# A change to a kernel

A Trainium2 kernel in raw Bass. Each change is traced through the code before it is run; then its result is given, and at the end why.

## The inputs

From the reference program:

~~~python
D_MODEL = 1024
BATCH = 1
SEQ = 256
DEPTH = 2
CHUNK = 64
PLE_DIM = 256
RMS_EPS = 1e-6
LRU_WIDTH = D_MODEL // 2
LRU_BLOCKS = 8
LRU_BLOCK = LRU_WIDTH // LRU_BLOCKS
CONV_WIDTH = 4
LRU_C = 8.0
ATT_HEADS = 8
ATT_HEAD_DIM = 64
ATT_WIDTH = ATT_HEADS * ATT_HEAD_DIM
IDX_HEADS = 8
IDX_DIM = 64
MAX_TOP_K = 256
Q_BLOCK = 128
N_BUCKETS = 32
MAX_DISTANCE = 128
EV_SPLIT = (LRU_WIDTH, LRU_WIDTH, ATT_WIDTH, ATT_WIDTH, ATT_WIDTH, IDX_HEADS * IDX_DIM, IDX_DIM, IDX_HEADS)
EV_IN = LRU_WIDTH * 2 + ATT_WIDTH * 3 + IDX_HEADS * IDX_DIM + IDX_DIM + IDX_HEADS
EV_OUT = LRU_WIDTH + ATT_WIDTH
RET_HEADS = 8
RET_QK_DIM = D_MODEL // RET_HEADS
RET_V_DIM = 2 * D_MODEL // RET_HEADS
RET_QK_WIDTH = RET_HEADS * RET_QK_DIM
RET_V_WIDTH = RET_HEADS * RET_V_DIM
OD_SPLIT = (RET_QK_WIDTH, RET_QK_WIDTH, RET_V_WIDTH, RET_V_WIDTH)
OD_IN = 2 * RET_QK_WIDTH + 2 * RET_V_WIDTH
ROPE_BASE = 10000.0
GN_EPS = 1e-5
N_GROUPS = 4
EXPERTS_PER_GROUP = 8
TOP_K_EXPERTS = 2
~~~

The reference program's inputs, by name, type and shape:

~~~text
x: float32 [1, 256, 1024]
p: float32 [2, 1, 256, 256]
rel_bias: float32 [32, 8]
mix_norm_g: float32 [2, 1024]
ffn_norm_g: float32 [2, 1024]
ple_norm_g: float32 [2, 1024]
ev_w_in: float32 [1, 1024, 3144]
ev_conv_w: float32 [1, 4, 512]
ev_conv_b: float32 [1, 512]
ev_lru_wa: float32 [1, 8, 64, 64]
ev_lru_ba: float32 [1, 512]
ev_lru_wx: float32 [1, 8, 64, 64]
ev_lru_bx: float32 [1, 512]
ev_lru_lambda: float32 [1, 512]
ev_q_norm_g: float32 [1, 64]
ev_k_norm_g: float32 [1, 64]
ev_w_out: float32 [1, 1024, 1024]
od_w_in: float32 [1, 1024, 6144]
od_gn_g: float32 [1, 2048]
od_w_out: float32 [1, 2048, 1024]
moe_w_group: float32 [2, 1024, 4]
moe_w_expert: float32 [2, 1024, 32]
moe_w_gate: float32 [2, 32, 1024, 512]
moe_w_up: float32 [2, 32, 1024, 512]
moe_w_down: float32 [2, 32, 512, 1024]
ple_w_up: float32 [2, 256, 1024]
ple_w_gate: float32 [2, 1024, 1024]
~~~

## The kernel

This version passes the check below. Parts that the changes do not touch are left out, as marked.

~~~python
from contextlib import ExitStack
import concourse.bass as bass
from concourse import mybir
ALU = mybir.AluOpType
ACT = mybir.ActivationFunctionType
F32 = mybir.dt.float32
I32 = mybir.dt.int32
BF16 = mybir.dt.bfloat16
AX = mybir.AxisListType.X
ds = bass.ds
P = 128
D = 1024
KD = D // P
S = 256
NT = S // P
BLK = 512
SLOT = KD * BLK
RING = 6
NSLOT = 10
# ... lines 20 to 28 left out
NE = 32
# ... lines 30 to 35 left out
TOK = 32
UNITS = S // TOK
QUARTERS = 4
QD = D // QUARTERS
# ... lines 40 to 43 left out
BANKS = 8
# ... lines 45 to 50 left out
class Loads:
    def __init__(self):
        even = [("iq", 0), ("q", 1), ("xa", 2), ("k", 3), ("ga", 4), ("v", 5), ("out0", 0), ("out1", 1)]
        odd = [("gate0_0", 7), ("gate0_1", 9), ("rq0", 0), ("rq1", 1), ("rk0", 2), ("rk1", 3), ("rv0", 4), ("rv1", 5),
# ... lines 55 to 57 left out
        self.at, self.turn, used = {}, {}, [0] * (NSLOT + 1)
        for name, slot in sum(self.plain, [("up0", NSLOT), ("up1", NSLOT)]):
            used[slot] += not name.startswith("gate")
            self.at[name], self.turn[name] = slot, used[slot]
# ... lines 62 to 65 left out
def ring_turn(kind, e):
    return e % DEPTH if kind != GATE or e < DEPTH else (e - 1) % DEPTH
def earlier(l, kind, j):
    apart = DEPTH if kind == GATE else LAST
# ... lines 70 to 75 stand in the diff
GATE_LAG, BACK_LAG = 2, 4
HEAD_STEPS = NH + BACK_LAG
def pe_jobs():
    jobs = []
# ... lines 80 to 86 stand in the diff
    jobs += ["kn0", "kn1", "xa0", "xa1"] + [f"logit{t}_{c}" for t in range(NT) for c in range(4)]
    jobs += ["ga0", "ga1"] + [f"lru{m}" for m in range(4)] + ["v0"]
    jobs += ["probT00_0", "probT10_0", "probT11_0", "v1", "probT00_1", "probT10_1", "probT11_1", "pv0", "pv1"]
    jobs += [f"out_{t}{n}" for t in range(2) for n in range(2)] + ["gain0"]
    jobs += moe(0) + after(0) + first_tile
    jobs += ["rq0_0", "rq1_0", "mixT1_10", "mixT1_11", "rq0_1", "rq1_1"]
    jobs += [f"rq0T_{t}" for t in range(NT)]
    for m, w in enumerate(SEVEN):
# ... lines 95 to 105 left out
    jobs += moe(1) + after(1)
    return jobs
def banks_of(jobs):
    fixed = {}
    for l in range(2):
        fixed |= {f"up{l}_00": 1, f"up{l}_01": 3, f"up{l}_10": 2, f"up{l}_11": 7, f"count{l}": 4, f"route{l}_0": 6 + l,
                  f"route{l}_1": 7 - l, f"ffnT{l}_00": 4, f"ffnT{l}_01": 7 - l, f"ffnT{l}_10": 0, f"ffnT{l}_11": 5}
        fixed |= {f"{w}_{i}": 4 * (1 - m % 2) + "abcd".index(i[0]) for m, w in enumerate(SEVEN) for i in PRODUCTS}
# ... lines 114 to 120 stand in the diff
        if name in fixed:
            b = fixed[name]
        elif name in LAST_BANKS:
            b = bank[LAST_BANKS[name]]
# ... lines 125 to 128 left out
        bank[name], turn[name] = b, used[b]
    return bank, turn
def trunk(nc, x, ple_norm_g, ev_w_in, ev_w_out, od_w_in, od_w_out, moe_w_gate, moe_w_up, moe_w_down, ple_w_up,
          ple_w_gate, l_kept, l_bias, l_index, l_lru, l_route, l_p, c_rope, c_decay, out):
    loads = Loads()
    JOBS = pe_jobs()
    assert len(set(JOBS)) == len(JOBS)
    BANK, TURN = banks_of(JOBS)
    bias_scratch = nc.dram_tensor("bias_scratch", (NH, BLK), F32).ap()
    bias_copies = nc.dram_tensor("bias_copies", (P, NH * BLK), F32).ap()
    with ExitStack() as ctx:
        def sb(name, shape, dt=F32):
            return ctx.enter_context(nc.sbuf_tensor(name, shape, dt))
        def sem(name):
            return ctx.enter_context(nc.semaphore(name))
        big = sb("big", [P, TAIL])
        ring = big[:, 0:NSLOT * SLOT].rearrange("p (s n) -> p s n", s=NSLOT)
        arena = big[:, RING * SLOT:TAIL]
        h = sb("h", [P, NT, D])
        xn = sb("xn", [P, NT * D])
        xT = sb("xT", [P, KD, S])
# ... lines 150 to 152 left out
        ident, before, ones, headmean = (cmain[:, i * P:(i + 1) * P] for i in range(4))
# ... lines 154 to 179 left out
        ps = ctx.enter_context(nc.psum_tensor("ps", [P, BANKS, 512], F32))
        def view(off, *dims, base=arena):
            n = 1
            for d in dims:
                n *= d
            assert base is not arena or off + n <= 18720, off + n
            v = base[:, off:off + n]
            names = "abcd"[:len(dims)]
            if len(dims) == 1:
                return v
            return v.rearrange(f"p ({' '.join(names)}) -> p {' '.join(names)}", **dict(zip(names, dims)))
        xT2 = xT[:, :, :].rearrange("p k s -> p (k s)")
        lent = h[:, :, :].rearrange("p t d -> p (t d)").rearrange("p (k n) -> p k n", k=KD // 2)
        def held(i, k, cols):
            return big[:, i * SLOT:i * SLOT + k * cols].rearrange("p (k n) -> p k n", k=k)
        def slot(name, k, cols):
            return held(loads.at[name], k, cols)
# ... lines 197 to 215 left out
        v_t = view(0, NT, 512, base=xn)
        iqT = view(1024, 4, S, base=xn)
        ybT = view(0, 4, S, base=xT2)
# ... lines 219 to 227 left out
        rota = view(0, 2, 2, 512, base=xn)
        ro_start = 9216
        T2, T3, T4 = (view(ro_start + 1024 * i, HALF, VD) for i in range(3))
# ... lines 231 to 233 left out
        def out_quarters():
            return [held(loads.at[f"rout{2 + i}"], HALF, D)[:, :, BLK * j:BLK * j + BLK] for i in range(2) for j in range(2)]
        OS1, OS2, OS3, OS4 = (xT2[:, BLK * i:BLK * i + BLK].rearrange("p (k s) -> p k s", k=HALF) for i in range(4))
        OT2, OT3 = (view(SLOT + HALF * BLK * i, HALF, BLK) for i in range(2))
        OP1, OP5, OP7, OU2 = (view(o1, BLK) for o1 in (0, BLK, 4 * BLK, 5 * BLK))
        OA11, OA21, OA12, OA22 = (yT[2 + i][:, :, t * P:(t + 1) * P] for i in range(2) for t in range(NT))
        S1, S2, S3 = (view(17024 + 512 * i, HALF, P) for i in range(3))
# ... lines 241 to 247 stand in the diff
        o = NSLOT * SLOT - RING * SLOT
        pick = view(o, NT, TOK); o += 64
        xe = view(o, KD, TOK); o += 256
        apart = view(o, NT, TOK); o += 64
        share = view(o, NT, TOK); o += 64
        o = NSLOT * SLOT - RING * SLOT + BLK
# ... lines 254 to 258 left out
        yb = view(o, QD); o += 256
        landed = [sem(f"landed{i}") for i in range(NSLOT + 1)]
        weights_landed = [[sem(f"{w}_landed{j}") for w in ("gate", "up", "down")] for j in range(DEPTH)]
        spare_landed = sem("spare_landed")
        h_seeded, lent_landed = sem("h_seeded"), sem("lent_landed")
        gate_piece_landed = [sem(f"gate_piece_landed{i}") for i in range(4)]
# ... lines 265 to 267 left out
        bank_free = [sem(f"bank_free{i}") for i in range(BANKS)]
# ... lines 269 to 276 left out
        dve_step, act_step = sem("dve_step"), sem("act_step")
# ... lines 278 to 295 left out
        h_ready = sem("h_ready")
# ... lines 297 to 301 left out
        first_pick = sem("first_pick")
        weigh_begun, share_ready = sem("weigh_begun"), sem("share_ready")
        picked_full, gu_full, share_full, y_full = (sem("picked_full"), sem("gu_full"), sem("share_full"), sem("y_full"))
        tanh_done, share_taken, y_taken = sem("tanh_done"), sem("share_taken"), sem("y_taken")
# ... lines 306 to 313 stand in the diff
        sums_ready, tiles_ready, values_ready = sem("sums_ready"), sem("tiles_ready"), sem("values_ready")
        gn_ready, gn_root = sem("gn_ready"), sem("gn_root")
        gtanh_ready, gtanh_used, ret_y_ready = sem("gtanh_ready"), sem("gtanh_used"), sem("ret_y_ready")
        ro_ready = sem("ro_ready")
        def bank(name):
            return ps[:, BANK[name], :]
        def full(eng, name):
            eng.wait_ge(bank_full[BANK[name]], TURN[name])
        def emptied(name, ins):
            ins.then_inc(bank_free[BANK[name]], 1)
        def taken(eng, name):
            eng.wait_ge(bank_free[BANK[name]], TURN[name])
        def units(l, e):
            return UNITS * (NE * l + 1) + e * UNITS
        def pick_units(l, e):
            return UNITS * (NE + 1) * l + e * UNITS
        def done(l, e):
            return UNITS * NE * l + e * UNITS
# ... lines 332 to 337 left out
            def sync(self):
                self.eng.wait_ge(self.sem, self.n)
        def bc(ap, axis, shape):
            return ap.unsqueeze(axis).to_broadcast(shape)
        even = ev_w_in[0].rearrange("(k p) n -> p k n", p=P)
        oddw = od_w_in[0].rearrange("(k p) n -> p k n", p=P)
        COL = {"xa": 0, "ga": 512, "q": 1024, "k": 1536, "v": 2048, "iq": 2560}
        eg = [moe_w_gate[l].rearrange("e (p k) n -> p e k n", p=P) for l in range(2)]
# ... lines 346 to 352 stand in the diff
            RELEASE[f"rq{c}"], RELEASE[f"rk{c}"] = f"rq{c}_1", f"rk{c}_c2"
        def product_of(m, t):
            return rkraw[:, t, :] if m < 2 else rv[:, t, (m - 2) * 512:(m - 1) * 512]
        def quarters(m):
            w = held(loads.at[SEVEN[m]], KD, BLK)
            return [w[:, HALF * i:HALF * i + HALF, VD * j:VD * j + VD] for i in range(2) for j in range(2)]
# ... lines 359 to 361 left out
        def _(sync):
            def source(name):
                i = loads.at[name]
                if name in COL:
                    return held(i, KD, BLK), even[:, :, COL[name]:COL[name] + BLK]
                if name.startswith("out"):
                    k0 = 4 * int(name[3])
                    return held(i, 4, D), ev_w_out[0].rearrange("(k p) n -> p k n", p=P)[:, k0:k0 + 4, :]
                if name.startswith("up"):
                    return held(i, 2, D), ple_w_up[int(name[2])].rearrange("(k p) n -> p k n", p=P)
                if name.startswith("gate"):
                    k0 = 4 * int(name[6])
                    return held(i, 4, D), ple_w_gate[int(name[4])].rearrange("(k p) n -> p k n", p=P)[:, k0:k0 + 4, :]
                if name.startswith("rout"):
                    k0 = 4 * int(name[4])
                    return held(i, 4, D), od_w_out[0].rearrange("(k p) n -> p k n", p=P)[:, k0:k0 + 4, :]
                c0 = {"rq": 0, "rk": D, "rv": 2 * D, "rg": 4 * D}[name[:2]] + BLK * int(name[2])
# ... lines 379 to 385 left out
            def expert_read(l, kind, e):
                sync.wait_ge(y_full if kind == DOWN else gu_full, units(l, e) + UNITS)
# ... lines 388 to 431 left out
            for l in range(2):
                for name, _ in loads.plain[l][RING * (1 - l):]:
                    plain(name)
                for e in range(DEPTH):
                    for kind in range(3):
# ... lines 437 to 444 left out
                        elif i == RING + 1 and l == 0:
                            sync.wait_ge(block_read, BLOCK_READ["out0"])
                            sync.dma_start(held(SPARE, KD, BLK), eg[l][:, AHEAD[1], :, :]).then_inc(spare_landed, 16)
# ... lines 448 to 451 left out
                if l:
                    full(sync, "rout_10")
                    sync.wait_ge(out_parts_used, 1)
                    sync.dma_start(held(SPARE, KD, BLK), eg[l][:, AHEAD[1], :, :]).then_inc(spare_landed, 16)
                sync.wait_ge(h_seeded, QUARTERS * (l + 1))
                sync.dma_start(lent, eu[l][:, LENT[1], 0:KD // 2, :]).then_inc(lent_landed, 16)
                full(sync, f"up{l}_11")
# ... lines 459 to 462 left out
                sync.dma_start(held(EXPERT_SLOTS[l][0][UP], KD, BLK)[:, KD // 2:KD, :],
# ... lines 464 to 477 left out
                    last_halves(l, kind)
                for e in range(NE - DEPTH, NE):
                    for kind in range(3):
# ... lines 481 to 488 stand in the diff
            sync.wait_ge(stored, 32 * NT)
        @block.tensor
        def _(pe):
            next_job = [0]
            def begin(name):
                j = next_job[0]
                assert JOBS[j] == name, (JOBS[j], name)
                next_job[0] += 1
                if TURN[name] > 1:
                    pe.wait_ge(bank_free[BANK[name]], TURN[name] - 1)
                return bank(name)
            def end(name, ins):
                ins.then_inc(bank_full[BANK[name]], 1)
            def arrived(name):
                pe.wait_ge(landed[loads.at[name]], 16 * loads.turn[name])
                return name
            def transposes(name, sources, base=0):
                b = begin(name)
                for i, src in enumerate(sources):
                    ins = nc.tensor.transpose(b[:, i * P:(i + 1) * P], src, ident)
                end(name, ins)
            def features(names, w, rhs):
                for half, name in enumerate(names):
                    b = begin(name)
                    for i in range(2):
                        m = 2 * half + i
# ... lines 515 to 517 left out
                    end(name, ins)
            def tokens(names, w, first=0):
                for t, name in enumerate(names, first):
                    b = begin(name)
                    for k in range(KD):
                        ins = nc.tensor.matmul(b, xT[:, k, t * P:(t + 1) * P], w[:, k, :], start=k == 0,
                                               stop=k == KD - 1)
                    end(name, ins)
            def rows(name, lhs, blocks, kper, tiles=range(NT)):
                part = held_rows(name, tiles, kper)
                for i, blk in enumerate(blocks):
                    part(lhs, blk, i * kper, kper * len(blocks))
# ... lines 530 to 548 stand in the diff
                                end(job, ins)
                    if blk in BLOCK_READ:
                        ins.then_inc(block_read, 1)
                return part
            def gain_rows(l):
                b = begin(f"gain{l}")
                pe.wait_ge(dgain_ready, l + 1)
                for q in range(QUARTERS):
                    ins = nc.tensor.matmul(b[TOK * q:TOK * q + TOK, 0:QD], ones[:, 0:TOK], dgain[:, 2 * q:2 * q + 2, :],
                                           start=True, stop=True)
                end(f"gain{l}", ins)
            xn_t = xn[:, :].rearrange("p (t d) -> p t d", t=NT)
# ... lines 561 to 568 left out
            features(["iq0", "iq1"], slot(arrived("iq"), KD, BLK), xT)
            b = begin("ikw")
            pe.wait_ge(ikw_loaded, 16)
            for k in range(KD):
                ins = nc.tensor.matmul(b[0:HD + NH, 0:S], wikw[:, k, HD:HD + HD + NH], xT[:, k, :], start=k == 0,
# ... lines 574 to 659 left out
            for s in (gu_full, share_full, y_full):
                pe.sem_inc(s, UNITS)
            def moe(l):
# ... lines 663 to 681 left out
                def settled(b):
                    pe.wait_ge(bank_free[b], max(TURN[j] for j in JOBS[:next_job[0]] if BANK[j] == b))
# ... lines 684 to 760 left out
                def combine(by):
                    for t in range(NT):
                        for q in range(QUARTERS):
                            ins = nc.tensor.matmul(ps[:, q, t * QD:(t + 1) * QD], shareT[TOK * q:TOK * q + TOK, t * P:(t + 1) * P],
                                                   yb[TOK * q:TOK * q + TOK, :], start=False, stop=True,
                                                   skip_group_check=True)
                    ins.then_inc(combined, by)
                def step(e, n, j, peeled=None):
                    u, p = units(l, e), pick_units(l, e)
                    pe.wait_ge(xe_ready, u + UNITS)
                    gate_up(n, j, UNITS, peeled)
                    gather(p + 2 * UNITS, UNITS)
                    pe.wait_ge(share_ready, done(l, e) + UNITS)
                    turn_share(UNITS)
                    pe.wait_ge(hidT_ready, u + UNITS)
                    down(n, j, UNITS, peeled)
                    pe.wait_ge(share_taken, u + UNITS)
                    pe.wait_ge(y_taken, u + UNITS)
                    if peeled == 0:
                        pe.wait_ge(h_seeded, QUARTERS * (l + 1))
                    combine(UNITS)
                def chunks(e, n, j, peeled=None):
                    with pe.Fori(1, UNITS + 1) as c:
# ... lines 784 to 794 left out
                def experts(one):
                    for e in range(EARLY):
                        one(e, (e // DEPTH, e // DEPTH), e % DEPTH, e)
                    with pe.Fori(0, (LAST - EARLY) // DEPTH) as it:
                        for j in range(DEPTH):
                            one(it * DEPTH + EARLY + j, (it + (EARLY - 1 + j) // DEPTH, it + (EARLY + j) // DEPTH),
# ... lines 801 to 821 stand in the diff
                gather(None, UNITS)
                embed(1, 1, 1)
                for b in (5, 6):
                    settled(b)
                for q in range(1, QUARTERS):
                    begin(f"acc{l}_{q}")
                    pe.sem_inc(bank_full[BANK[f"acc{l}_{q}"]], 1)
                pe.wait_ge(info_ready, l + 1)
                count = pe.value_load(most[0:1, l:l + 1], min_val=0, max_val=S)
                at = next_job[0]
                pe.br_cond(count < TOK + 1, on_true=f"narrow{l}", on_false=f"wide{l}")
                with nc.body(f"narrow{l}", valid_engines=[pe.engine]):
                    experts(step)
                    onward = pe.mark_branch_hint_location()
                    after()
                    pe.br(f"combined{l}").branch_hint(onward)
                with nc.body(f"wide{l}", valid_engines=[pe.engine]):
                    next_job[0] = at
                    pe.wait_ge(h_seeded, QUARTERS * (l + 1))
                    experts(chunks)
                    after()
                    pe.br(f"combined{l}")
                nc.switch_bb(f"combined{l}")
            def first_rows(t):
                pe.wait_ge(xn_ready, NT * 2 + t + 1)
                for c in range(2):
                    transposes(f"mixT1_{t}{c}", [xn_t[:, t, k * P:(k + 1) * P] for k in range(4 * c, 4 * c + 4)])
# ... lines 849 to 861 left out
            def products(m):
                arrived(SEVEN[m])
                B11, T1, B21, B22 = quarters(m)
                operands = {"a": (A11, B11), "c": (S3, T3), "b": (S1, T1), "d": (S2, T2), "a2": (A12, B21), "b2": (S4, B22),
                            "c2": (A22, T4)}
                tiles = {"c": 1, "b": 2, "d": 3, "c2": 4}
                for i in PRODUCTS:
# ... lines 869 to 872 left out
                    lhs, rhs = operands[i]
                    for k in range(HALF):
                        ins = nc.tensor.matmul(b, lhs[:, k, :], rhs[:, k, :], start=k == 0 and len(i) == 1, stop=k == HALF - 1,
                                               skip_group_check=True)
# ... lines 877 to 925 left out
            B11, OT1, B21, B22 = out_quarters()
            OT4 = OT1
            def out_product(job, lhs, rhs, fresh=True):
                b = begin(job) if fresh else bank(job)
                for k in range(HALF):
                    ins = nc.tensor.matmul(b, lhs[:, k, :], rhs[:, k, :], start=k == 0 and fresh, stop=k == HALF - 1,
                                           skip_group_check=True)
# ... lines 933 to 935 left out
            pe.sem_inc(bank_full[BANK["rout_11"]], 1)
# ... lines 937 to 948 left out
        def _(act):
            a = Steps(act, act_step)
            sc = nc.scalar
# ... lines 952 to 960 left out
            def copy_out(name, dst, src, scale=1.0):
                full(act, name)
                emptied(name, sc.activation(dst, src, ACT.Copy, scale=scale))
            def scaled_half(name, g, t):
                full(act, name)
                for i in range(4):
                    ins = sc.activation(xT[:, 4 + i, t * P:(t + 1) * P], bank(name)[:, i * P:(i + 1) * P], ACT.Identity,
                                        scale=g[:, 4 + i:5 + i])
# ... lines 969 to 976 left out
            sc.activation(sp[:, 1, :], sp[:, 0, :], ACT.Exp, scale=-1.0).then_inc(lamexp_ready, 1)
# ... lines 978 to 1001 left out
            def roots(which):
                for i in range(2):
# ... lines 1004 to 1007 left out
                    act.sem_inc(qstd_ready, 1)
# ... lines 1009 to 1037 left out
            sc.activation(gsq, gsq, ACT.Tanh, scale=GELU_C).then_inc(gelu_tanh, 1)
# ... lines 1039 to 1041 left out
            sc.activation(tz, thr, ACT.Tanh).then_inc(az_ready, 1)
            act.wait_ge(usq_ready, 1)
            sc.activation(tz, tz, ACT.Sqrt).then_inc(uroot_ready, 1)
            copy_out("v0", v_t[:, 0, :], bank("v0"))
            sc.activation(sp[:, 0, :], sp[:, 4, :], ACT.Exp, scale=-1.0).then_inc(exp_loaded, 1)
# ... lines 1047 to 1055 left out
            for s in (tanh_done, share_taken, y_taken):
                act.sem_inc(s, UNITS)
            def mixed(t):
                scaled_half(f"mixT1_{t}1", gmix[:, 1, :], t)
            def moe(l):
# ... lines 1061 to 1074 left out
                def seed(q):
                    sc.activation(ps[:, q, :].rearrange("p (t n) -> p t n", t=NT), h[:, :, q * QD:(q + 1) * QD],
                                  ACT.Copy).then_inc(h_seeded, 1)
                full(act, f"route{l}_1")
                for q, half in ((1, "00"), (3, "01"), (2, "10")):
                    embedded(int(half[0]), int(half[1]))
                    taken(act, f"up{l}_{half}")
                    seed(q)
                full(act, f"acc{l}_0")
                seed(0)
                act.wait_ge(rlog_ready, l + 1)
                sc.activation(ex, ex, ACT.Exp).then_inc(rexp_ready, 1)
                embedded(1, 1)
                act.wait_ge(info_ready, l + 1)
                def tanh(value, by):
                    act.wait_ge(gu_full, value)
                    sc.activation(th[0:2 * TOK].rearrange("p b n -> p (b n)"), ps[0:2 * TOK, 5, 0:2 * P], ACT.Tanh,
                                  scale=0.5).then_inc(tanh_done, by)
                def take_share(value, by):
                    act.wait_ge(share_full, value)
                    sc.activation(shareT, ps[:, 6, 0:S], ACT.Copy).then_inc(share_taken, by)
                def take_y(value, by):
                    act.wait_ge(y_full, value)
                    sc.activation(yb, ps[:, 7, 0:QD], ACT.Copy).then_inc(y_taken, by)
                count = act.value_load(most[0:1, l:l + 1], min_val=0, max_val=S)
                with act.If(count < TOK + 1):
                    with act.Fori(0, NE) as e:
                        for take in (tanh, take_share, take_y):
                            take(units(l, e) + UNITS, UNITS)
                with act.Else():
                    with act.Fori(0, NE) as e:
# ... lines 1106 to 1121 stand in the diff
            moe(0)
            norm(2, lambda t: (h_ready, NT * 2 + t + 1), (1,))
            mixed(1)
            def turned_out(j):
                i, c = divmod(j, 2)
                for t in range(NT):
                    name = f"{ROTATED[j]}T_{t}"
                    copy_out(name, rkT[:, i, 4 * c:4 * c + 4, t * P:(t + 1) * P],
                             bank(name).rearrange("p (h s) -> p h s", h=4))
            turned_out(0)
            for m, w in enumerate(SEVEN):
# ... lines 1133 to 1135 left out
                for i, dst in (("a", P1c), ("c", P7c), ("b", P5c)):
                    copy_out(f"{w}_{i}", dst, bank(f"{w}_{i}")[:, 0:VD])
                if m == 1:
                    act.wait_ge(rot_parts, 5)
                copy_out(f"{w}_a2", product_of(m, 0)[:, 0:VD], bank(f"{w}_a2")[:, 0:VD])
                if m < 3:
                    turned_out(m + 1)
            for n in range(8):
# ... lines 1144 to 1147 left out
                sc.activation(rota[:, n % 2, 0, :], bank(name), ACT.Tanh, scale=0.5).then_inc(gtanh_ready, 1)
# ... lines 1149 to 1152 left out
        def _(dve):
            v = Steps(dve, dve_step)
            ve = nc.vector
            def normalise(i, t):
                dve.wait_ge(sumsq_ready, NT * i + t + 1)
                ve.tensor_scalar(nrm[:, 2 + t:3 + t], nrm[:, t:t + 1], 1.0 / D, EPS, ALU.mult,
                                 ALU.add).then_inc(ms_ready, 1)
                dve.wait_ge(rstd_ready, NT * i + t + 1)
                ve.tensor_scalar(xn[:, t * D:(t + 1) * D], h[:, t, :], nrm[:, 2 + t:3 + t], None,
                                 ALU.mult).then_inc(xn_ready, 1)
# ... lines 1163 to 1166 left out
            def add_rows(name, norm=None):
                for t in range(NT):
                    for half in range(2):
                        job = f"{name}_{t}{half}"
# ... lines 1171 to 1174 left out
                    dve.sem_inc(h_ready, 1)
                    if t == 0 and norm is not None:
                        normalise(norm, 0)
            for s in (xe_ready, gated_done, hid_done, hidT_ready):
                dve.sem_inc(s, UNITS)
# ... lines 1180 to 1329 left out
            def mixed(t):
                scaled_half(f"mixT1_{t}0", gmix[:, 1, :], t)
            def moe(l):
# ... lines 1333 to 1377 left out
                ve.tensor_tensor(ex[:, :, NG + 1:], allowed, top[:, :, 0:1].to_broadcast([P, NT, NE]),
                                 ALU.subtract).then_inc(rlog_ready, 1)
# ... lines 1380 to 1387 left out
                dve.sem_inc(info_ready, 1)
                taken(dve, f"count{l}")
                dve.sem_inc(rk_ready, 1)
# ... lines 1391 to 1407 left out
                def turn_picked(value, pick_value, turn, by):
                    dve.wait_ge(picked_full, pick_value)
                    ve.transpose(xe, ps[:, 4, 0:QD].rearrange("p (m k) -> p k m", k=KD)).then_inc(xturn_done, by)
# ... lines 1411 to 1429 left out
                def scaled():
# ... lines 1431 to 1434 left out
                    ve.tensor_scalar(nrm[:, 2:4], nrm[:, 0:2], 1.0 / D, EPS, ALU.mult, ALU.add).then_inc(ple_ms_ready, 1)
                    dve.wait_ge(ple_rstd_ready, l + 1)
                    dve.wait_ge(pleg_loaded, 32 * (l + 1))
                    dve.wait_ge(gu_full, units(l, DEPTH) + UNITS)
                    for n in range(2 * NT):
                        t, half = divmod(n, 2)
                        cols = slice(half * BLK, (half + 1) * BLK)
# ... lines 1442 to 1447 left out
                at = v.n
# ... lines 1449 to 1459 left out
                with dve.Else():
                    v.n = at
                    weighed()
                    with dve.Fori(0, EARLY) as e:
                        with dve.Fori(1, UNITS + 1) as c:
                            turn_picked(units(l, e) + c, pick_units(l, e) + UNITS + c, done(l, e) + c, 1)
                            hidden(units(l, e) + c, 1)
                    scaled()
                    with dve.Fori(EARLY, NE) as e:
# ... lines 1469 to 1503 stand in the diff
                ve.tensor_tensor(S3, A11, A21, ALU.subtract).then_inc(sums_ready, 1)
                dve.wait_ge(sums_ready, 2)
                ve.tensor_tensor(S2, S1, A11, ALU.subtract).then_inc(sums_ready, 1)
                dve.wait_ge(sums_ready, 3)
                ve.tensor_tensor(S4, A12, S2, ALU.subtract).then_inc(sums_ready, 1)
            def third_tile(m):
                dve.wait_ge(landed[loads.at[SEVEN[m]]], 16 * loads.turn[SEVEN[m]])
                B11, B12, B21, B22 = quarters(m)
                ve.tensor_tensor(T3, B22, B12, ALU.subtract).then_inc(tiles_ready, 1)
            def first_tile(m):
                B11, B12, B21, B22 = quarters(m)
                ve.tensor_tensor(B12, B12, B11, ALU.subtract).then_inc(tiles_ready, 1)
            def second_tile(m):
                B11, T1, B21, B22 = quarters(m)
                dve.wait_ge(tiles_ready, 4 * m + 2)
                ve.tensor_tensor(T2, B22, T1, ALU.subtract).then_inc(tiles_ready, 1)
            def fourth_tile(m):
                B11, T1, B21, B22 = quarters(m)
                dve.wait_ge(tiles_ready, 4 * m + 3)
                ve.tensor_tensor(T4, B21, T2, ALU.subtract).then_inc(tiles_ready, 1)
# ... lines 1524 to 1535 left out
            for c in range(2):
                for t in range(NT):
# ... lines 1538 to 1541 left out
                    dve.sem_inc(rot_parts, 1)
# ... lines 1543 to 1546 left out
            for m, w in enumerate(SEVEN):
# ... lines 1548 to 1569 left out
                if m < 2:
# ... lines 1571 to 1573 left out
                    for t in range(NT):
                        rotate(4 + 2 * m + t, rkraw[:, t, :], v)
                        v.sync()
                        dve.sem_inc(rot_parts, 1)
            B11, B12, B21, B22 = out_quarters()
# ... lines 1579 to 1584 left out
            for hd in range(HEAD_STEPS):
                if hd < NH:
# ... lines 1587 to 1594 left out
                    dve.sem_inc(inner_ready, 1)
# ... lines 1596 to 1616 left out
                if 0 <= n < NH:
# ... lines 1618 to 1623 left out
                    dve.sem_inc(gtanh_used, 1)
                    for g in (2 * c, 2 * c + 1):
                        taken(dve, f"ro{g}")
                    cols = ro[:, t, c * 512:(c + 1) * 512]
                    ve.tensor_tensor(cols, cols, rota[:, n % 2, 1, :], ALU.mult).then_inc(ret_y_ready, 1)
                if hd == NH + GATE_LAG:
                    for c in (2, 3):
                        dve.wait_ge(landed[loads.at[f"rout{c}"]], 16 * loads.turn[f"rout{c}"])
                    ve.tensor_tensor(OT3, B22, B12, ALU.subtract).then_inc(out_tiles_ready, 1)
                    ve.tensor_tensor(B12, B12, B11, ALU.subtract).then_inc(out_tiles_ready, 1)
                    dve.wait_ge(out_tiles_ready, 2)
                    ve.tensor_tensor(OT2, B22, B12, ALU.subtract).then_inc(out_tiles_ready, 1)
# ... lines 1636 to 1642 left out
            ve.tensor_tensor(OS3, OA11, OA21, ALU.subtract).then_inc(out_sums_ready, 1)
            dve.wait_ge(out_sums_ready, 2)
            ve.tensor_tensor(OS2, OS1, OA11, ALU.subtract).then_inc(out_sums_ready, 1)
            dve.wait_ge(out_sums_ready, 3)
            ve.tensor_tensor(OS4, OA12, OS2, ALU.subtract).then_inc(out_sums_ready, 1)
# ... lines 1648 to 1652 left out
            ve.tensor_tensor(B12, B21, OT2, ALU.subtract).then_inc(out_tiles_ready, 1)
# ... lines 1654 to 1670 left out
            for job, part in (("rout_00", h11), ("rout_01", h12), ("rout_10", h21)):
# ... lines 1672 to 1674 left out
                if job == "rout_01":
                    dve.sem_inc(h_ready, 1)
                    normalise(3, 0)
            taken(dve, "rout_11")
            dve.sem_inc(h_ready, 1)
            moe(1)
        @block.gpsimd
        def _(pool):
# ... lines 1683 to 1700 left out
            def moe(l):
                root(2 * l + 1)
                def pick_rows(e, columns, turn, by):
                    po.tensor_tensor(apart, bc(columns, 1, [P, NT, TOK]),
                                     rk[:, 0, :, ds(e, 1)].to_broadcast([P, NT, TOK]),
                                     ALU.subtract).then_inc(apart_ready, by)
                    pool.wait_ge(apart_ready, turn)
                    pool.sem_inc(pick_begun, 1)
                    po.tensor_scalar(pick, apart, 0.0, None, ALU.is_equal).then_inc(pick_ready, by)
                def weigh(e, turn, by):
                    pool.wait_ge(pick_ready, turn)
                    pool.sem_inc(weigh_begun, 1)
# ... lines 1713 to 1718 left out
                with pool.If(count < TOK + 1):
                    for first_done in (apart_ready, pick_ready):
                        pool.sem_inc(first_done, UNITS)
# ... lines 1722 to 1733 left out
                with pool.Else():
                    pool.wait_ge(wgt_ready, l + 1)
                    def picked_and_weighed(e, c):
                        pool.wait_ge(picked_full, pick_units(l, e) + UNITS + c - 1)
# ... lines 1738 to 1748 left out
                pool.sem_inc(pick_ready, UNITS)
            moe(0)
            root(2)
            pool.wait_ge(h_ready, NT * 3)
# ... lines 1753 to 1767 left out
def _constants():
# ... lines 1769 to 1785 left out
    big = 8 + (np.log(np.maximum(n, 1).astype(f) / f(8)) / f(math.log(128 / 8)) * f(8)).astype(np.int32)
# ... lines 1787 to 1789 left out
    half = P // 2
# ... lines 1791 to 1834 left out
~~~

## The check

Each version is built for the chip and then run in the instruction-level simulator with its race detector on. The run must end, and the outputs must be finite and agree with the reference within bounds. A version can fail by a data race, a semaphore race, a deadlock, NaN or inf, wrong values, a read of memory that it has not written, or a refusal by the build. The simulator fills memory that was never written with NaN and refuses most reads of bytes that still belong to an earlier tile. The race detector takes semaphore waits and drains, with what follows from them, as order. Queue order serves between TensorE's matmuls and transposes, except in the row-tile case below; on another engine it does not order a compute instruction's write after an earlier compute instruction's read, whatever the distance. It also counts as data races, when nothing orders them, two engines on one PSUM bank and 32-partition quadrant, reads included; two matmuls from different row tiles of one tiling mode into one bank and quadrant; and two Pool instructions in which different Q7 cores both read or both write the same 16 partitions, the cores being counted from each operand's start partition. A wait on an engine's compute instruction covers its earlier compute instructions. Most reads of SBUF or PSUM bytes last written under another tensor's name are refused, padding included.

## Change 1, to the kernel above

~~~diff
--- before.py
+++ after.py
@@ -70,6 +70,8 @@
     return l * sum(ring_turn(kind, e) == j for e in range(NE) if e != apart)
 ROTATED = ("rq0", "rq1", "rk0", "rk1")
 PRODUCTS = "a", "c", "b", "d", "a2", "b2", "c2"
+GATE_ORDER = ("a", "a2", "b", "d", "b2", "c", "c2"), ("a", "b", "d", "c", "b2", "c2", "a2")
+GATE_PARTS = (((0, 0), (0, 1), (1, 1), (1, 0)), ((1, 1), (0, 1), (1, 0), (0, 0)))
 HALF = KD // 2
 SEVEN = ("rk0", "rk1", "rv0", "rv1", "rv2", "rv3")
 LAST_BANKS = {"last_b": "yT3_0", "last_d": "yT3_1", "last_c": "gain1"}
@@ -80,7 +82,8 @@
     xt = lambda w: [f"{w}_{c}" for c in range(4)]
     moe = lambda l: ([f"ffnT{l}_00", f"ffnT{l}_01", f"up{l}_00", f"route{l}_0", f"ffnT{l}_10", f"ffnT{l}_11", f"up{l}_01",
                       f"route{l}_1", f"up{l}_10", f"acc{l}_0", f"count{l}", f"up{l}_11"] + [f"acc{l}_{q}" for q in range(1, QUARTERS)])
-    after = lambda l: [f"{w}{l}_{t}{i}" for t in range(2) for w in ("hT", "gate") for i in range(2)]
+    after = lambda l: ([f"hT{l}_00", f"hT{l}_01", f"gate{l}_a", f"hT{l}_10", f"hT{l}_11"] +
+                       [f"gate{l}_{i}" for i in GATE_ORDER[l][1:]])
     first_tile = ["mixT1_00", "mixT1_01"]
     jobs += [f"mixT0_{t}{c}" for t in range(NT) for c in (1, 0)] + ["iq0", "iq1", "ikw", "bias"]
     jobs += ["q0", "iwT"] + [f"dots{t}_{c}" for t in range(NT) for c in range(4)] + ["q1", "k0", "qn0", "qn1", "k1"]
@@ -114,7 +117,8 @@
         fixed |= {f"{w}T_{t}": 5 - 4 * (m % 2) + 2 * t for m, w in enumerate(ROTATED) for t in range(NT)}
         fixed |= {f"mixT1_{i}{j}": 2 * i + j for i in range(2) for j in range(2)}
         fixed |= {f"acc{l}_{q}": q for q in range(QUARTERS)}
-        fixed |= {f"{w}{l}_{i}{j}": 4 + 2 * i + j for w in ("hT", "gate") for i in range(2) for j in range(2)}
+        fixed |= {f"hT{l}_00": 4, f"hT{l}_01": 5, f"hT{l}_10": 7, f"hT{l}_11": 4}
+        fixed |= {f"gate{l}_{i}": b for i, b in (("a", 6), ("a2", 6), ("b", 7), ("d", 0), ("b2", 1), ("c", 2), ("c2", 3))}
     bank, turn, used = {}, {}, [0] * BANKS
     following = 0
     for name in jobs:
@@ -241,7 +245,14 @@
         S4 = view(15872, HALF, P)
         A11, A21, A12, A22 = (xT[:, HALF * i:HALF * i + HALF, t * P:(t + 1) * P] for i in range(2) for t in range(NT))
         ple = view(0, NT, D)
-        sig, sigp = view(3 * D, 2, 512), view(2 * D, 2, 512)
+        sig = view(2 * D, 2 * NT, BLK)
+        gate_part, gate_rest = (view(D + BLK * i, BLK, base=xn) for i in range(2))
+        GS1, GS2, GS3, GS4 = (view((NSLOT - RING) * SLOT + BLK * i, HALF, P) for i in range(4))
+        GT2, GT3 = (view(2 * SLOT + HALF * BLK * i, HALF, BLK) for i in range(2))
+        def gate_quarters(l):
+            return [held(loads.at[f"gate{l}_{i}"], HALF, D)[:, :, BLK * j:BLK * j + BLK] for i in range(2) for j in range(2)]
+        def fourth_gate_tile(l):
+            return held(0, HALF, BLK) if l else gate_quarters(0)[2]
         gT = view((NSLOT - RING) * SLOT + 2 * D, KD, TOK)
         dgain = view(D, KD, P, base=xn)
         raw = xT2.rearrange("p (t d) -> p t d", t=NT)
@@ -306,8 +317,10 @@
         xturn_done, xe_ready, gated_done, hid_done, hidT_ready = (sem("xturn_done"), sem("xe_ready"), sem("gated_done"),
                                                                   sem("hid_done"), sem("hidT_ready"))
         combined = sem("combined")
+        sum_left, sum_right = sem("sum_left"), sem("sum_right")
         ple_scaled = sem("ple_scaled")
-        sig_ready, sig_used = sem("sig_ready"), sem("sig_used")
+        gate_sums_ready, gate_tiles_ready = sem("gate_sums_ready"), sem("gate_tiles_ready")
+        gate_sum_ready, gate_tanh_ready = sem("gate_sum_ready"), sem("gate_tanh_ready")
         rot_parts, rot_ready = sem("rot_parts"), sem("rot_ready")
         inner_ready = sem("inner_ready")
         out_sums_ready, out_tiles_ready, out_parts_used = sem("out_sums_ready"), sem("out_tiles_ready"), sem("out_parts_used")
@@ -346,7 +359,7 @@
         eu = [moe_w_up[l].rearrange("e (p k) n -> p e k n", p=P) for l in range(2)]
         ed = [moe_w_down[l].rearrange("e (p k) n -> p e k n", p=P) for l in range(2)]
         RELEASE = {"iq": "iq1", "q": "q1", "xa": "xa1", "k": "k1", "ga": "ga1", "v": "v1", "out1": "out_11",
-                   "up0": "up0_11", "up1": "up1_11", "rout2": "rout_10", "rout3": "rout_10", "gate0_0": "gate0_11", "gate0_1": "gate0_11"}
+                   "up0": "up0_11", "up1": "up1_11", "rout2": "rout_10", "rout3": "rout_10", "gate0_0": "gate0_c2", "gate0_1": "gate0_c2"}
         for c in range(4):
             RELEASE[f"rv{c}"], RELEASE[f"rg{c}"] = f"rv{c}_c2", f"rg{c}_1"
         for c in range(2):
@@ -481,8 +494,7 @@
                         holder[EXPERT_SLOTS[l][ring_turn(kind, e)][kind]] = expert_read, l, kind, e
             for name, _ in loads.plain[2]:
                 plain(name)
-            for n in range(2 * NT):
-                t, half = divmod(n, 2)
+            for n, (t, half) in enumerate(GATE_PARTS[1]):
                 cols = slice(half * BLK, (half + 1) * BLK)
                 sync.wait_ge(half_ready, n + 1)
                 sync.dma_start(out[0, t * P:(t + 1) * P, cols], h[:, t, cols]).then_inc(stored, 16)
@@ -530,19 +542,14 @@
             def held_rows(name, tiles=range(NT), kper=4, ended=True):
                 banks = {}
                 def part(lhs, blk, k0, kt):
-                    pieces = blk.startswith("gate")
-                    w = slot(blk if pieces else arrived(blk), kper, D)
+                    w = slot(arrived(blk), kper, D)
                     for t in tiles:
                         jobs = [f"{name}_{t}{half}" for half in range(2)]
                         turns = [(half, kk) for half in range(2) for kk in range(kper)]
-                        if pieces and k0 == 0:
-                            turns = [(half, kk) for kk in range(kper) for half in range(2)]
                         for half, kk in turns:
                             job, k = jobs[half], k0 + kk
                             if k == 0:
                                 banks[job] = begin(job)
-                            if pieces and half == 0 and kk % 2 == 0:
-                                pe.wait_ge(gate_piece_landed[k // 2], 16 * (int(blk[4]) + 1))
                             ins = nc.tensor.matmul(banks[job], lhs(k, t), w[:, kk, half * 512:(half + 1) * 512],
                                                    start=k == 0, stop=k == kt - 1)
                             if k == kt - 1 and ended:
@@ -801,21 +808,43 @@
                                 (EARLY + j) % DEPTH)
                     one(LAST, (LAST // DEPTH, LAST // DEPTH), LAST % DEPTH, LAST)
                 def after():
-                    def turn_sums(t):
-                        pe.wait_ge(h_ready, NT * (3 * l + 1) + t + 1)
-                        for c in range(2):
-                            transposes(f"hT{l}_{t}{c}", [h[:, t, k * P:(k + 1) * P] for k in range(4 * c, 4 * c + 4)])
-                    turn_sums(0)
-                    for t in range(NT):
-                        for c in range(2):
-                            taken(pe, f"hT{l}_{t}{c}")
-                        part = held_rows(f"gate{l}", (t,))
-                        for i in range(2):
-                            part(lambda k, t: xT[:, k, t * P:(t + 1) * P], f"gate{l}_{i}", 4 * i, 8)
-                            if (t, i) == (0, 0):
-                                turn_sums(1)
-                            if (l, t, i) == (0, 1, 0):
-                                first_rows(0)
+                    def turn_sums(t, c):
+                        pe.wait_ge((sum_left, sum_right)[c], NT * l + t + 1)
+                        transposes(f"hT{l}_{t}{c}", [h[:, t, k * P:(k + 1) * P] for k in range(4 * c, 4 * c + 4)])
+                    B11, T1, B21, B22 = gate_quarters(l)
+                    operands = {"a": (A11, B11), "a2": (A12, B21), "b": (GS1, T1), "d": (GS2, GT2), "b2": (GS4, B22),
+                                "c": (GS3, GT3), "c2": (A22, fourth_gate_tile(l))}
+                    needs = {"b": (1, 1), "d": (2, 2), "b2": (4, 2), "c": (3, 3), "c2": (4, 4)}
+                    def gate_product(i, ks=range(HALF)):
+                        name = f"gate{l}_{i}"
+                        b = bank(name) if ks[0] else begin(name)
+                        if i in needs and ks[0] == 0:
+                            pe.wait_ge(gate_sums_ready, 4 * l + needs[i][0])
+                            pe.wait_ge(gate_tiles_ready, 4 * l + needs[i][1])
+                        lhs, rhs = operands[i]
+                        for k in ks:
+                            if len(i) == 1 + (i == "a2") and i[0] == "a" and k % 2 == 0:
+                                pe.wait_ge(gate_piece_landed[2 * (i == "a2") + k // 2], 16 * (l + 1))
+                            ins = nc.tensor.matmul(b, lhs[:, k, :], rhs[:, k, :], start=k == 0 and i != "a2",
+                                                   stop=k == HALF - 1, skip_group_check=True)
+                        if ks[-1] == HALF - 1:
+                            end(name, ins)
+                    for c in range(2):
+                        turn_sums(0, c)
+                    taken(pe, f"hT{l}_00")
+                    gate_product("a", range(2))
+                    for c in range(2):
+                        turn_sums(1, c)
+                    gate_product("a", range(2, HALF))
+                    for i in GATE_ORDER[l][1:]:
+                        if i == "a2":
+                            taken(pe, f"hT{l}_01")
+                        if (l, i) == (0, "c2"):
+                            gate_product(i, range(2))
+                            first_rows(0)
+                            gate_product(i, range(2, HALF))
+                        else:
+                            gate_product(i)
                 embed(1, 1, 0)
                 settled(4)
                 pe.wait_ge(first_pick, l + 1)
@@ -1106,16 +1135,25 @@
                         with act.Fori(1, UNITS + 1) as c:
                             for take in (tanh, take_share, take_y):
                                 take(units(l, e) + c, 1)
-                for n in range(4):
-                    if n < NT:
-                        t = n
-                        copy_out(f"hT{l}_{t}1", xT[:, 4:8, t * P:(t + 1) * P], bank(f"hT{l}_{t}1").rearrange(
-                            "p (m s) -> p m s", m=4))
-                    name = f"gate{l}_{n // 2}{n % 2}"
-                    if n >= 2:
-                        act.wait_ge(sig_used, 4 * l + n - 1)
-                    full(act, name)
-                    emptied(name, sc.activation(sig[:, n % 2, :], bank(name), ACT.Tanh, scale=0.5))
+                for t in range(NT):
+                    act.wait_ge(combined, UNITS * NE * (l + 1))
+                    sc.activation(h[:, t, BLK:D].rearrange("p (q n) -> p q n", q=2), ps[:, 2:4, t * QD:(t + 1) * QD],
+                                  ACT.Copy).then_inc(sum_right, 1)
+                for t in range(NT):
+                    copy_out(f"hT{l}_{t}1", xT[:, 4:8, t * P:(t + 1) * P], bank(f"hT{l}_{t}1").rearrange(
+                        "p (m s) -> p m s", m=4))
+                copy_out(f"gate{l}_a", gate_part, bank(f"gate{l}_a"))
+                made = 3 * l
+                for n, (t, half) in enumerate(GATE_PARTS[l]):
+                    own = sig[:, 2 * t + half, :]
+                    if (t, half) == (0, 0):
+                        full(act, f"gate{l}_a2")
+                        emptied(f"gate{l}_a2", sc.activation(own, bank(f"gate{l}_a2"), ACT.Tanh, scale=0.5))
+                        act.sem_inc(gate_tanh_ready, 1)
+                    else:
+                        made += 1
+                        act.wait_ge(gate_sum_ready, made)
+                        sc.activation(own, own, ACT.Tanh, scale=0.5).then_inc(gate_tanh_ready, 1)
                     if n == 1 and l == 0:
                         norm(2, lambda t: (h_ready, NT * 2 + t + 1), (0,))
                         mixed(0)
@@ -1469,35 +1507,105 @@
                         with dve.Fori(1, UNITS + 1) as c:
                             turn_picked(units(l, e) + c, pick_units(l, e) + UNITS + c, done(l, e) + c, 1)
                             hidden(units(l, e) + c, 1)
-                for t in range(NT):
-                    hq = h[:, t, :].rearrange("p (q n) -> p q n", q=QUARTERS)
+                B11, B12, B21, B22 = gate_quarters(l)
+                T1, GT4 = B12, fourth_gate_tile(l)
+                def sum_out(t):
                     dve.wait_ge(combined, UNITS * NE * (l + 1))
-                    ve.tensor_copy(hq, ps[:, 0:QUARTERS, t * QD:(t + 1) * QD]).then_inc(h_ready, 1)
-                    if t == 1:
-                        dve.wait_ge(h_ready, NT * (3 * l + 2))
-                        for q in range(QUARTERS):
-                            dve.sem_inc(bank_free[BANK[f"acc{l}_{q}"]], 1)
+                    ve.tensor_copy(h[:, t, 0:BLK].rearrange("p (q n) -> p q n", q=2),
+                                   ps[:, 0:2, t * QD:(t + 1) * QD]).then_inc(sum_left, 1)
+                def turned_out(t):
                     full(dve, f"hT{l}_{t}0")
                     emptied(f"hT{l}_{t}0", ve.tensor_copy(xT[:, 0:4, t * P:(t + 1) * P],
                                                           bank(f"hT{l}_{t}0").rearrange("p (m s) -> p m s", m=4)))
-                for n in range(4):
-                    t, half = divmod(n, 2)
-                    cols = slice(half * 512, (half + 1) * 512)
-                    taken(dve, f"gate{l}_{t}{half}")
-                    ve.scalar_tensor_tensor(out=sigp[:, n % 2, :], in0=sig[:, n % 2, :], scalar=1.0,
-                                            in1=ple[:, t, cols], op0=ALU.add, op1=ALU.mult).then_inc(sig_used, 1)
-                    dve.wait_ge(sig_used, 4 * l + n + 1)
-                    ins = ve.scalar_tensor_tensor(out=h[:, t, cols], in0=sigp[:, n % 2, :], scalar=0.5, in1=h[:, t, cols],
+                def token_part(out, left, right, op, after):
+                    if after:
+                        dve.wait_ge(gate_sums_ready, 4 * l + after)
+                    ve.tensor_tensor(out, left, right, op).then_inc(gate_sums_ready, 1)
+                def weight_part(out, left, right, after):
+                    if after:
+                        dve.wait_ge(gate_tiles_ready, 4 * l + after)
+                    ve.tensor_tensor(out, left, right, ALU.subtract).then_inc(gate_tiles_ready, 1)
+                def part_sum(out, other, job, last=True):
+                    full(dve, f"gate{l}_{job}")
+                    ins = ve.tensor_tensor(out, other, bank(f"gate{l}_{job}"), ALU.add)
+                    if last:
+                        emptied(f"gate{l}_{job}", ins)
+                        dve.wait_ge(bank_free[BANK[f"gate{l}_{job}"]], TURN[f"gate{l}_{job}"])
+                    else:
+                        v(ins)
+                        v.sync()
+                def tanh_input(t, half, other, job):
+                    part_sum(sig[:, 2 * t + half, :], other, job)
+                    dve.sem_inc(gate_sum_ready, 1)
+                def gated(n):
+                    t, half = GATE_PARTS[l][n]
+                    own, cols = sig[:, 2 * t + half, :], slice(half * BLK, (half + 1) * BLK)
+                    dve.wait_ge(gate_tanh_ready, 4 * l + n + 1)
+                    v(ve.scalar_tensor_tensor(out=own, in0=own, scalar=1.0, in1=ple[:, t, cols], op0=ALU.add, op1=ALU.mult))
+                    v.sync()
+                    ins = ve.scalar_tensor_tensor(out=h[:, t, cols], in0=own, scalar=0.5, in1=h[:, t, cols],
                                                   op0=ALU.mult, op1=ALU.add)
                     if l == 1:
                         ins.then_inc(half_ready, 1)
-                        continue
-                    v(ins)
-                    if half == 1:
-                        v.sync()
-                        dve.sem_inc(h_ready, 1)
-                        normalise(2, t)
-                        mixed(t)
+                    else:
+                        v(ins)
+                def next_rows(t):
+                    v.sync()
+                    dve.sem_inc(h_ready, 1)
+                    normalise(2, t)
+                sum_out(0)
+                turned_out(0)
+                sum_out(1)
+                for i in range(2):
+                    dve.wait_ge(gate_piece_landed[i], 16 * (l + 1))
+                weight_part(T1, B12, B11, 0)
+                turned_out(1)
+                for summed in (sum_left, sum_right):
+                    dve.wait_ge(summed, NT * (l + 1))
+                dve.sem_inc(h_ready, NT)
+                for q in range(QUARTERS):
+                    dve.sem_inc(bank_free[BANK[f"acc{l}_{q}"]], 1)
+                for t in range(NT):
+                    for c in range(2):
+                        taken(dve, f"hT{l}_{t}{c}")
+                token_part(GS1, A21, A22, ALU.add, 0)
+                token_part(GS2, GS1, A11, ALU.subtract, 1)
+                for i in range(2, 4):
+                    dve.wait_ge(gate_piece_landed[i], 16 * (l + 1))
+                weight_part(GT2, B22, T1, 1)
+                token_part(GS3, A11, A21, ALU.subtract, 0)
+                weight_part(GT3, GT2, B11, 2)
+                token_part(GS4, A12, GS2, ALU.subtract, 2)
+                if l == 0:
+                    full(dve, f"gate{l}_a2")
+                weight_part(GT4, B21, GT2, 2)
+                taken(dve, f"gate{l}_a")
+                if l == 0:
+                    gated(0)
+                    part_sum(gate_part, gate_part, "d")
+                    part_sum(gate_rest, gate_part, "b")
+                    tanh_input(0, 1, gate_rest, "b2")
+                    gated(1)
+                    next_rows(0)
+                    part_sum(gate_part, gate_part, "c", False)
+                    tanh_input(1, 1, gate_rest, "c")
+                    mixed(0)
+                    tanh_input(1, 0, gate_part, "c2")
+                    gated(2)
+                    gated(3)
+                    next_rows(1)
+                    mixed(1)
+                else:
+                    part_sum(gate_part, gate_part, "d")
+                    part_sum(gate_rest, gate_part, "b")
+                    part_sum(gate_part, gate_part, "c", False)
+                    tanh_input(1, 1, gate_rest, "c")
+                    gated(0)
+                    tanh_input(0, 1, gate_rest, "b2")
+                    gated(1)
+                    tanh_input(1, 0, gate_part, "c2")
+                    gated(2)
+                    gated(3)
             moe(0)
             def token_sums():
                 ve.tensor_tensor(S1, A21, A22, ALU.add).then_inc(sums_ready, 1)
~~~

### Trace

1. Hunks in order.
- `GATE_ORDER` and `GATE_PARTS`: new product and output orders.
- `after` jobs: `hT` and gate names become seven Strassen-Winograd products.
- `banks_of`: hT00, 01, 10, 11 go to banks 4, 5, 7, 4. Products a, a2, b, d, b2, c, c2 go to 6, 6, 7, 0, 1, 2, 3.
- Views: `sig` has four blocks at arena 2048..4095. `gate_part` and `gate_rest` sit at xn 1024..2047. `GS1..4`, `GT2`, `GT3` and the fourth tile are new.
- Semaphores: `sum_left`, `sum_right` and four gate semaphores replace `sig_ready` and `sig_used`.
- `RELEASE`: gate0 slots are released by `gate0_c2`.
- Sync: the output stores follow `GATE_PARTS[1]`.
- PE: the `gate` special case leaves `held_rows`; `gate_product` arrives.
- ACT: right-half sum copies, the copy of product a, and tanh in a new order.
- DVE: left-half sums, operand sums, product sums, and `gated`.

2. Is the algebra right? A11=(k0,t0), A21=(k0,t1), A12=(k1,t0), A22=(k1,t1). S1=A21+A22, S2=S1-A11, S3=A11-A21, S4=A12-S2. T1=B12-B11 and T2=B22-T1. `GT3` = T2-B11 = B22-B12, and T4=B21-T2. C11=a+a2. `gate_part` = a+d and `gate_rest` = a+d+b. Output (0,1) adds b2 to `gate_rest`, (1,1) adds c to it, and (1,0) is a+d+c+c2. All four match the block product.

3. Do the PE jobs meet their banks? The order is hT00, hT01, a, hT10, hT11, a2, b, d, b2, c, c2 at l=0. `begin` for hT11 (bank 4) needs hT00 released, which DVE does in `turned_out(0)`. `begin` for a2 (bank 6) needs a released, done by ACT's `copy_out`. That copy reads the bank before a2 accumulates with `start` false, so the sum continues in place on set bits. d, b2, c and c2 take banks 0 to 3, whose `bank_free` DVE raises after both sum semaphores reach 2. No cycle appears here.

4. Sum copies: DVE reads banks 0 and 1 while ACT reads banks 2 and 3, both after `combined`. The banks differ, and the halves of `h` are disjoint. `turn_sums(t, c)` waits on `sum_left` for k 0..3 and on `sum_right` for k 4..7, the columns each copy wrote. `h_ready` rises by 2 only after both semaphores are waited for, so 2 becomes 4 at l=0, and `next_rows` makes it 5 and 6, matching ACT's `NT * 2 + t + 1`.

5. In-place tiles. `weight_part(T1, B12, B11, 0)` waits for gate pieces 0 and 1, the first weight half. At l=0 `GT4` overwrites B21, which a2 reads; `full(dve, f"gate{l}_a2")` stands before it. At l=1 the tile is `held(0, HALF, BLK)`. Who last used slot 0 there is in left-out lines. `gate_tiles_ready` runs T1=1, GT2=2, GT3=3, GT4=4, and `needs` asks b for 1, d and b2 for 2, c for 3, c2 for 4. `gate_sums_ready` runs GS1=1 to GS4=4, and b, d, c, b2 ask for 1, 2, 3, 4. They agree.

6. Could `mixed(0)` spoil a live operand? It writes xT at t=0. The product still open is c2, reading A22 at t=1. DVE's first `next_rows` needs d, b and b2 full, all issued before `first_rows(0)`. b, d and b2 are complete by then. c reads GS3 rather than xT. `normalise(2, 0)` writes xn 0..1023, away from `gate_part` at 1024. Clean.

7. DVE to ACT handoff. `tanh_input` calls `part_sum`, where `emptied(...)` is followed by `dve.wait_ge(bank_free[...], TURN[...])`, and only then `dve.sem_inc(gate_sum_ready, 1)`. The increment therefore follows completion of the add. ACT waits `made` = 1, 2, 3 at l=0 and 4, 5, 6 at l=1. Covered.

8. Does the ACT to DVE handoff have the same cover? For three parts it does: `sc.activation(own, own, ...).then_inc(gate_tanh_ready, 1)` is attached to the instruction. For (0,0) the lines are
`emptied(f"gate{l}_a2", sc.activation(own, bank(f"gate{l}_a2"), ACT.Tanh, scale=0.5))`
`act.sem_inc(gate_tanh_ready, 1)`.
The activation increments only `bank_free[6]`. The `sem_inc` is a separate sequencer instruction with no wait between. The Trainium skill's PSUM page says a sequencer-only instruction waits for earlier ones to be dispatched, not completed, so such an increment is no completion signal.

9. Does DVE wait on something else that covers this write? At l=0, GATE_PARTS[0][0] is (0,0), so `own` is `sig[:, 0, :]`, arena 2048..2559. DVE runs `full(dve, "gate0_a2")`, which is PE's completion. It then issues `GT4` and `taken(dve, "gate0_a")`, which asks `bank_free[6]` for the turn of a, one below that of a2. Next comes `gated(0)`: `dve.wait_ge(gate_tanh_ready, 1)`, then the `scalar_tensor_tensor` that reads and rewrites `own`. The count 1 comes from the loose `sem_inc`. No wait for `bank_free[6]` at a2's turn stands anywhere between. ACT's write of 512 columns and DVE's read and write of the same bytes are unordered.

10. Could a later ACT step order it? The n=1 activation waits `gate_sum_ready` 1, which DVE raises only after `gated(0)` is issued. Its increment makes 2, too late for `gated(0)`. The race stands.

11. At l=1 part (0,0) is n=3. There the loose increment can also arrive before the n=2 activation's attached one, so DVE's wait for 7 could be met by either. That is a semaphore race of the same origin, met much later.

12. Remaining: stores. `half_ready` n+1 follows `GATE_PARTS[1]`, and DVE's `gated` order is the same. `gate_part` for a is written by ACT and guarded by `taken(dve, gate_a)`; DVE's `v.sync()` covers the c sum.

13. Weighing: algebra, bank turns, tiles and h handoffs hold on the printed lines. The fault in steps 8 and 9 is met first, in layer 0, and exists on every schedule because no edge covers the activation's write. Forecast: the race detector reports ACT's tanh write of `sig` block 0 against DVE's `gated(0)`. The layer 1 semaphore race ranks below it.

Verdict before the run: it fails with a data race (chance of passing: 6 in 100).

### Result

The version failed with a data race.

~~~text
RaceCondition: Single-core race (core 0)
READ(big) without proper synchronization with prior op WRITE(big) which is Activation instruction #214, but this READ is only synchronized with Activation instructions through #213.
Prior Instruction I-5217 : ACT Activation wait:S[bank_full6]>=10 out=[dt.float32@big_set+26624:[[43296, 128], [1, 512]]] in=[dt.float32@ps_set+3072:[[4096, 128], [1, 512]], 0, 0.5, 0] func=ActivationFunctionType.Tanh  update:S[bank_free6]++1
Current Instruction I-6027 : DVE TensorScalarPtr wait:S[gate_tanh_ready]>=1 out=[dt.float32@big_set+26624:[[43296, 128], [1, 512]]] in=[dt.float32@big_set+26624:[[43296, 128], [1, 512]], 1, dt.float32@big_set+24576:[[43296, 128], [1, 512]]] op0=AluOpType.add reverse0=False op1=AluOpType.mult reverse1=False apply_transpose=False is_tensor_scalar_addr=False is_scalar_tensor_tensor=True is_tensor_tensor_scan=False negate_second_output=False  update:S[dve_step]++1
~~~

## Trying a fix

Steps 8 and 9 found this fault. Prior instruction I-5217 is the ACT tanh on `gate0_a2`, Activation #214, whose only update is `bank_free6`; current instruction I-6027 is the DVE instruction of `gated(0)`, covered only through #213. Step 11's early increment in layer 1 comes from the same unguarded `sem_inc`.

~~~diff
--- before.py
+++ after.py
@@ -1150,4 +1150,5 @@
                         full(act, f"gate{l}_a2")
                         emptied(f"gate{l}_a2", sc.activation(own, bank(f"gate{l}_a2"), ACT.Tanh, scale=0.5))
+                        taken(act, f"gate{l}_a2")
                         act.sem_inc(gate_tanh_ready, 1)
                     else:
~~~

`taken` makes ACT wait for the tanh's own `bank_free` increment before it raises `gate_tanh_ready`, in both layers, so `gated(0)` and `gated(3)` read a finished block. In layer 1 that wait also covers the preceding ACT tanh, which closes the count race. No total changes, and the wait needs no other engine after the tanh. The remaining risk is a fault that this one hid, chiefly in the slots reused by the new views, whose other holders stand in left-out lines. Chance of passing: 80 in 100.

The patched version passed the check.

The pass confirms that `taken(act, f"gate{l}_a2")` orders the tanh write before `gated(0)`; the patched version was not run on a chip. It cures the fault, and in layer 1 the same wait should remove the count race of step 11, which no run showed alone. With it, ACT issues nothing more until the tanh completes. A DVE wait for a2's turn in `gated`, with the loose increment dropped and the counts renumbered, would also serve by the code.

## Why change 1 failed

The deciding rule is from the Trainium skill's PSUM page: a sequencer-only increment waits for dispatch of earlier engine instructions, not for their completion. By that page a chip could let DVE read stale or half-written values (not run). Before the change, `taken(dve, f"gate{l}_{t}{half}")` stood before each read and waited on the increment attached to the tanh.

The trace in hindsight. The forecast was right. Steps 8 and 9 decided it, and step 10 rightly ruled out a later ACT step. Step 1 misstates the job list, since the four `hT` jobs stay and only the gate jobs become seven products. Step 11's second fault holds by the code: in layer 1 the loose increment can bring the count to 7 while the n=2 activation is unfinished. The message does not report it (not run alone), and in the patched version ACT's wait for the n=3 tanh also covers the n=2 activation. Step 5 left the earlier use of slot 0 in layer 1 open on left-out lines; the patched version keeps that tile and passes, which settles it for the simulator only.

To carry over. When a change adds a semaphore for an engine's result, check that each increment is attached to the producing instruction or to a later compute instruction of that engine, or follows a wait on its completion or a drain; an instruction whose own increment already goes to another semaphore is where a loose one slips in.
